# FFN down-projection tiles: weight conversions put in an explicit order and the tile loop run under a hand-fixed PE/Activation/DVE schedule

A Trainium2 kernel in Tile, reviewed for correctness before it was run.

## The reference

~~~python
import math
import jax, jax.numpy as jnp
from jax import lax
import numpy as np
D_MODEL = 1024
BATCH = 1
SEQ = 256
DEPTH = 2
CONV_WIDTH = D_MODEL
CONV_K = 3
POOL_WIDTH = D_MODEL
POOL_GROUPS = 4
POOL_WINDOWS = (2, 4, 8, 16)
N_HEADS = 16
N_KV_HEADS = 4
HEAD_DIM = D_MODEL // N_HEADS
WINDOW = 128
BLOCK = 128
N_BUCKETS = 32
MAX_DISTANCE = 128
N_BRANCHES = 3
D_FF = -(-8 * D_MODEL // (3 * 256)) * 256
EPS = 1e-6
NEG_INF = -1e30
Q_WIDTH = N_HEADS * HEAD_DIM
KV_WIDTH = N_KV_HEADS * HEAD_DIM
IN_SIZES = (CONV_WIDTH, CONV_WIDTH, CONV_WIDTH, POOL_WIDTH, Q_WIDTH, KV_WIDTH, KV_WIDTH,
            D_MODEL, D_MODEL, D_MODEL)
IN_TOTAL = sum(IN_SIZES)
kernel_name = "hybrid_conv_pool_swa_encoder"
def rms_norm(x, g):
    xf = x.astype(jnp.float32)
    y = xf * lax.rsqrt(jnp.mean(xf * xf, axis=-1, keepdims=True) + EPS)
    return (y * g.astype(jnp.float32)).astype(x.dtype)
def split_points():
    pts, acc = [], 0
    for s in IN_SIZES[:-1]:
        acc += s
        pts.append(acc)
    return pts
def t5_bucket(rel):
    half = N_BUCKETS // 2
    max_exact = half // 2
    ret = jnp.where(rel > 0, half, 0)
    n = jnp.abs(rel)
    nf = jnp.maximum(n, 1).astype(jnp.float32)
    large = max_exact + (jnp.log(nf / max_exact) / math.log(MAX_DISTANCE / max_exact)
                         * (half - max_exact)).astype(jnp.int32)
    large = jnp.minimum(large, half - 1)
    return ret + jnp.where(n < max_exact, n, large)
def short_conv_mixer(b_gate, c_gate, xin, conv_w, w_out):
    u = c_gate * xin
    y = lax.conv_general_dilated(u, conv_w, window_strides=(1,),
                                 padding=[(CONV_K // 2, CONV_K // 2)],
                                 dimension_numbers=("NWC", "WIO", "NWC"),
                                 feature_group_count=u.shape[-1])
    return (b_gate * y) @ w_out
def multiscale_pool_mixer(u, w_pool, pool_scale):
    B, S, W = u.shape
    cg = W // POOL_GROUPS
    uf = u.astype(jnp.float32).reshape(B, S, POOL_GROUPS, cg)
    cs = jnp.pad(jnp.cumsum(uf, axis=1), ((0, 0), (1, 0), (0, 0), (0, 0)))
    t = jnp.arange(S)
    outs = []
    for gi, w in enumerate(POOL_WINDOWS):
        lo = jnp.maximum(t - w // 2, 0)
        hi = jnp.minimum(t + (w - 1 - w // 2), S - 1)
        csg = cs[:, :, gi]
        s = jnp.take(csg, hi + 1, axis=1) - jnp.take(csg, lo, axis=1)
        cnt = (hi - lo + 1).astype(jnp.float32)[None, :, None]
        outs.append(s / cnt - uf[:, :, gi])
    p = jnp.stack(outs, axis=2).astype(u.dtype)
    y = jnp.einsum("bsgc,gcd->bsgd", p, w_pool).reshape(B, S, W)
    return y * pool_scale
def windowed_gqa(q, k, v, rel_bias, sink):
    B, S, _ = q.shape
    nb = S // BLOCK
    G = N_HEADS // N_KV_HEADS
    qb = q.reshape(B, nb, BLOCK, N_KV_HEADS, G, HEAD_DIM)
    pad = ((0, 0), (BLOCK, BLOCK), (0, 0))
    kp = jnp.pad(k, pad).reshape(B, nb + 2, BLOCK, N_KV_HEADS, HEAD_DIM)
    vp = jnp.pad(v, pad).reshape(B, nb + 2, BLOCK, N_KV_HEADS, HEAD_DIM)
    kb = jnp.concatenate([kp[:, :-2], kp[:, 1:-1], kp[:, 2:]], axis=2)
    vb = jnp.concatenate([vp[:, :-2], vp[:, 1:-1], vp[:, 2:]], axis=2)
    scores = jnp.einsum("bnqhgd,bnkhd->bhgnqk", qb, kb,
                        preferred_element_type=jnp.float32) * (HEAD_DIM ** -0.5)
    qi = jnp.arange(BLOCK)[:, None]
    kj = jnp.arange(3 * BLOCK)[None, :]
    rel = kj - BLOCK - qi
    bias = rel_bias[t5_bucket(rel)].astype(jnp.float32)
    bias = jnp.transpose(bias, (2, 0, 1)).reshape(N_KV_HEADS, G, 1, BLOCK, 3 * BLOCK)
    kabs = jnp.arange(nb)[:, None, None] * BLOCK + kj[None] - BLOCK
    valid = (jnp.abs(rel)[None] <= WINDOW) & (kabs >= 0) & (kabs < S)
    scores = jnp.where(valid, scores + bias, NEG_INF)
    sink_l = sink.astype(jnp.float32).reshape(N_KV_HEADS, G, 1, 1, 1)
    m = jnp.maximum(jnp.max(scores, axis=-1, keepdims=True), sink_l)
    p = jnp.exp(scores - m)
    denom = jnp.sum(p, axis=-1, keepdims=True) + jnp.exp(sink_l - m)
    p = (p / denom).astype(v.dtype)
    out = jnp.einsum("bhgnqk,bnkhd->bnqhgd", p, vb)
    return out.reshape(B, S, N_HEADS * HEAD_DIM)
def hybrid_layer(x, w_in, conv_w, w_a_out, w_pool, pool_scale, w_attn_out, sink, w_o,
                 g_mix, g_ffn, w_gu, w_down, rel_bias):
    h = rms_norm(x, g_mix)
    proj = h @ w_in
    b_a, c_a, x_a, u_p, q, k, v, ga, gp, gt = jnp.split(proj, split_points(), axis=-1)
    y_a = short_conv_mixer(b_a, c_a, x_a, conv_w, w_a_out)
    y_p = multiscale_pool_mixer(u_p, w_pool, pool_scale)
    y_t = windowed_gqa(q, k, v, rel_bias, sink) @ w_attn_out
    merged = jax.nn.sigmoid(ga) * y_a + jax.nn.sigmoid(gp) * y_p + jax.nn.sigmoid(gt) * y_t
    x = x + merged @ w_o
    h2 = rms_norm(x, g_ffn)
    gate, up = jnp.split(h2 @ w_gu, [D_FF], axis=-1)
    return x + (jax.nn.silu(gate) * up) @ w_down
def setup_inputs(seed: int = 0) -> dict:
    key = jax.random.key(seed)
    ks = jax.random.split(key, 16)
    nrm = lambda k, shape, scale: jax.random.normal(k, shape, jnp.float32) * scale
    cg = POOL_WIDTH // POOL_GROUPS
    return {
        "x": nrm(ks[0], (BATCH, SEQ, D_MODEL), 1.0),
        "w_in": nrm(ks[1], (DEPTH, D_MODEL, IN_TOTAL), D_MODEL ** -0.5),
        "conv_w": nrm(ks[2], (DEPTH, CONV_K, 1, CONV_WIDTH), CONV_K ** -0.5),
        "w_a_out": nrm(ks[3], (DEPTH, CONV_WIDTH, D_MODEL), CONV_WIDTH ** -0.5),
        "w_pool": nrm(ks[4], (DEPTH, POOL_GROUPS, cg, cg), cg ** -0.5),
        "pool_scale": 1.0 + nrm(ks[5], (DEPTH, POOL_WIDTH), 0.02),
        "w_attn_out": nrm(ks[6], (DEPTH, Q_WIDTH, D_MODEL), Q_WIDTH ** -0.5),
        "attn_sink": nrm(ks[7], (DEPTH, N_HEADS), 0.5),
        "w_o": nrm(ks[8], (DEPTH, D_MODEL, D_MODEL), D_MODEL ** -0.5),
        "g_mix": 1.0 + nrm(ks[9], (DEPTH, D_MODEL), 0.02),
        "g_ffn": 1.0 + nrm(ks[10], (DEPTH, D_MODEL), 0.02),
        "w_gu": nrm(ks[11], (DEPTH, D_MODEL, 2 * D_FF), D_MODEL ** -0.5),
        "w_down": nrm(ks[12], (DEPTH, D_FF, D_MODEL), D_FF ** -0.5),
        "rel_bias": nrm(ks[13], (N_BUCKETS, N_HEADS), 0.5),
        "g_final": 1.0 + nrm(ks[14], (D_MODEL,), 0.02),
    }
def reference(x, w_in, conv_w, w_a_out, w_pool, pool_scale, w_attn_out, attn_sink, w_o,
              g_mix, g_ffn, w_gu, w_down, rel_bias, g_final):
    for layer in range(DEPTH):
        x = hybrid_layer(x, w_in[layer], conv_w[layer], w_a_out[layer], w_pool[layer],
                         pool_scale[layer], w_attn_out[layer], attn_sink[layer], w_o[layer],
                         g_mix[layer], g_ffn[layer], w_gu[layer], w_down[layer], rel_bias)
    return rms_norm(x, g_final)
_drawn_inputs = setup_inputs
def setup_inputs(seed=0):
    import zlib
    import numpy as np
    out = dict(_drawn_inputs(seed))
    spreads = {}
    factors = {'pool_scale': 4.452,
     'attn_sink': 64.0,
     'g_ffn': 3.131,
     'g_final': 23.736,
     'rel_bias': 3.221}
    for name, (base, spread) in spreads.items():
        noise = np.random.default_rng([zlib.crc32(name.encode()), seed]).standard_normal(out[name].shape)
        drawn = base * np.exp(spread * noise) if base else spread * noise
        out[name] = __import__('jax').numpy.asarray(drawn.astype(out[name].dtype))
    for name, factor in factors.items():
        out[name] = (out[name] * factor).astype(out[name].dtype)
    return out
~~~

## The kernel before

This version passed the check below.

~~~python
import numpy as np
from contextlib import ExitStack
import concourse.bass as bass
import concourse.tile as tile
from concourse import mybir
from concourse._compat import with_exitstack
F32 = mybir.dt.float32
F32R = mybir.dt.float32r
AF = mybir.ActivationFunctionType
ALU = mybir.AluOpType
PSUM = bass.MemoryType.PSUM
DRAM = bass.MemoryType.DRAM
P = 128
D = 1024
T = 256
L = 2
KT = D // P
FT = 22
NQ = FT // 2
EPS = 1e-6
NEG = -1e30
CB, CC, CX, CU, CQ, CK, CV, CGA, CGP, CGT = 0, 8, 16, 24, 32, 40, 42, 44, 52, 60
CT = 16
HT = 8
HEADS = []
for _t in range(8):
    _p, _g = _t // 4, _t % 4
    HEADS += [4 * (2 * _p) + _g, 4 * (2 * _p + 1) + _g]
def slots():
    halves = [(k, part) for k in range(NQ - 2) for part in range(2)]
    out = {n: [] for n in range(4, SLOT0)}
    for i, n in enumerate(range(SLOT0, FT)):
        out[n] = [halves.pop(0) for _ in range(2 if i in DOUBLE else 1)]
    assert not halves
    return out
SLOT0 = 6
DOUBLE = (5, 11)
SLOTS = slots()
def plan_layer():
    out = []
    def inner(mat, ns, nk=KT):
        for n in ns:
            for k in range(nk):
                out.append((mat, k, n))
    def outer(mat, ns, nk=KT):
        for k in range(nk):
            for n in ns:
                out.append((mat, k, n))
    outer("in", (CK, CK + 1, CV, CV + 1))
    for q in range(2):
        inner("in", [CQ + 4 * q + j for j in range(4)])
    inner("in", [CGA + n for n in range(8)])
    for n in range(8):
        inner("in", (CC + n, CX + n, CB + n))
    inner("in", (CU, CU + 1))
    inner("a", range(8))
    for n in range(8):
        inner("in", (CGP + n, CGT + n))
        if n % 2 == 1 and n < 7:
            inner("in", (CU + n + 1, CU + n + 2))
        inner("t", (n,))
        out.extend(("pool", k, n) for k in range(2))
        if n >= 2:
            out.extend(("o", n - 2, m) for m in range(8))
    for j in range(4):
        out.extend(("o", k, m) for k in (6, 7) for m in (2 * j, 2 * j + 1))
    first, second = [("A", 0), ("B", 0)], [("C", 0), ("D", 0)]
    def down(forms, q):
        out.extend((f, q) for f, _ in forms)
    for q in range(NQ):
        ns = (2 * q, 2 * q + 1, FT + 2 * q, FT + 2 * q + 1)
        if q == 0:
            outer("gu", ns)
        elif q == 1:
            inner("gu", ns)
        else:
            for j in range(2):
                inner("gu", ns[j::2])
                for k, part in SLOTS[2 * q + j]:
                    down((first, second)[part], k)
    down(first + second, NQ - 2)
    down(first + second, NQ - 1)
    return out
def plan_all():
    chunks, jobs, where = [], [], {}
    pos, cur = 0, []
    for l in range(L):
        for key in plan_layer():
            if len(key) == 3:
                if len(cur) % HT == 0:
                    if not cur:
                        chunks.append(cur)
                    jobs.append((len(chunks) - 1, len(cur) // HT, pos))
                cur.append((l,) + key)
                if len(cur) == CT:
                    cur = []
                pos += 1
            else:
                assert not cur
                f, q = key
                if f == "A":
                    where[l, q] = len(chunks)
                    chunks.append((l, q))
                jobs.append((where[l, q], f, pos))
                pos += 2 if f == "B" else 4
    return chunks, jobs
CHUNKS, JOBS = plan_all()
NCH = len(CHUNKS)
FIRST = {}
for _c, _f, _p in JOBS:
    FIRST.setdefault(_c, _p)
@with_exitstack
def trunk(ctx, tc, wst, xT, chp, sinkb, rb, invc, gfin, ident_d, out):
    nc = tc.nc
    V, S, G, PE = nc.vector, nc.scalar, nc.gpsimd, nc.tensor
    const = ctx.enter_context(tc.tile_pool(name="const", bufs=1))
    dpool = ctx.enter_context(tc.tile_pool(name="dram", bufs=1, space=DRAM))
    wp = ctx.enter_context(tc.tile_pool(name="wp", bufs=3))
    act = ctx.enter_context(tc.tile_pool(name="act", bufs=1))
    tmp = ctx.enter_context(tc.tile_pool(name="tmp", bufs=2))
    psA = ctx.enter_context(tc.tile_pool(name="psA", bufs=4, space=PSUM))
    psB = ctx.enter_context(tc.tile_pool(name="psB", bufs=4, space=PSUM))
    uid = [0]
    def nm(s):
        uid[0] += 1
        return f"{s}{uid[0]}"
    raws, his, los, sums_ = {}, {}, {}, {}
    state = {"use": 0, "blk": 0, "dma": 0, "cv": 0, "ahead": 3 * HT}
    def dma_chunk(c):
        raw = wp.tile([P, CT * P], F32, name=f"raw{c}", tag="raw", bufs=3)
        if c < 2:
            for a, b, xa, xb in (((0, 4, 0, 1), (4, 8, 1, 2), (8, 16, 2, 4)), ((0, 8, 4, 6), (8, 16, 6, 8)))[c]:
                nc.sync.dma_start(raw[:, a * P:b * P], wst[c, :, a * P:b * P])
                nc.sync.dma_start(x[:, xa:xb], xT[:, xa:xb])
                if c == a == 0:
                    nc.sync.dma_start(ch, chp)
        else:
            nc.sync.dma_start(raw, wst[c])
            if isinstance(CHUNKS[c], tuple):
                t2 = act.tile([P, 4, T], F32, name=f"sumb{c}", tag="ya", bufs=4).rearrange("p a t -> p (a t)")
                nc.sync.dma_start(t2[:, 512:], wst[c, :, 1024:1536])
                sums_[c] = (None, t2)
        raws[c] = raw
    def convert(i):
        c, f, _ = JOBS[i]
        raw = raws[c]
        n = HT * P // 2 if f == "B" else HT * P
        if f in ("A", "B"):
            src = raw[:, 0:n] if f == "A" else raw[:, 2 * n:3 * n]
        elif f in ("C", "D"):
            src = sums_[c][f == "D"]
        else:
            src = raw[:, f * n:(f + 1) * n]
        if f in ("A", "C", "D"):
            hi, lo = (act.tile([P, 4, T], F32R, name=f"{k}{i}", tag="p" if f == "D" else "xz",
                               bufs=2 if f == "D" else 4).rearrange("p a t -> p (a t)") for k in ("hi", "lo"))
        elif f == "B":
            t = tmp.tile([P, HT * P], F32R, name=f"hl{i}", tag="bias", bufs=2)
            hi, lo = t[:, 0:n], t[:, n:2 * n]
        else:
            hi = wp.tile([P, HT * P], F32R, name=f"hi{i}", tag="hi", bufs=HB)
            lo = wp.tile([P, HT * P], F32R, name=f"lo{i}", tag="lo", bufs=HB)
        for a, b in (((0, 512), (512, 1024)) if i == 0 else ((0, n),)):
            S.activation(hi[:, a:b], src[:, a:b], AF.Copy)
            V.tensor_tensor(lo[:, a:b], src[:, a:b], hi[:, a:b].bitcast(F32), op=ALU.subtract)
        his[i], los[i] = hi, lo
        if f == "B":
            t = act.tile([P, 4, T], F32, name=f"sum{c}", tag="ya", bufs=4).rearrange("p a t -> p (a t)")
            b12 = raw[:, 3 * n:4 * n].unsqueeze(1).to_broadcast([P, 2, n])
            V.tensor_tensor(t.rearrange("p (a n) -> p a n", a=2),
                            raw[:, 0:2 * n].rearrange("p (a n) -> p a n", a=2), b12, op=ALU.add)
            t2 = sums_[c][1]
            V.tensor_tensor(t2[:, 0:n], t[:, 0:n], raw[:, n:2 * n], op=ALU.add)
            G.dma_start(t2[:, n:], t2[:, 0:n], accum_op=ALU.add)
            sums_[c] = (t, t2)
    def advance(pos, ahead=3 * HT):
        while state["dma"] < NCH and FIRST[state["dma"]] <= pos + 3 * CT - 1:
            dma_chunk(state["dma"])
            state["dma"] += 1
        while state["cv"] < len(JOBS) and JOBS[state["cv"]][2] <= pos + ahead:
            convert(state["cv"])
            state["cv"] += 1
    def take(key):
        if state["blk"] == 0:
            advance(JOBS[state["use"]][2], state["ahead"])
        c, h, _ = JOBS[state["use"]]
        i, j = state["use"], state["blk"]
        assert CHUNKS[c][h * HT + j] == key, (CHUNKS[c][h * HT + j], key)
        state["blk"] = (j + 1) % HT
        state["use"] += state["blk"] == 0
        return his[i][:, j * P:(j + 1) * P], los[i][:, j * P:(j + 1) * P]
    def take_forms(l, q, fs):
        out = []
        for f in fs:
            i = state["use"]
            advance(JOBS[i][2], state["ahead"])
            assert CHUNKS[JOBS[i][0]] == (l, q) and JOBS[i][1] == f and state["blk"] == 0
            state["use"] += 1
            for j in range(1 if f == "B" else 2):
                out.append((his[i][:, j * 512:(j + 1) * 512], los[i][:, j * 512:(j + 1) * 512]))
        return out
    def mm3(dst, key, xh, xl, start, stop, skip=False):
        wh, wl = take(key)
        PE.matmul(dst, wh, xh, start=start, stop=False, skip_group_check=skip)
        PE.matmul(dst, wh, xl, start=False, stop=False, skip_group_check=skip)
        last_mm[0] = PE.matmul(dst, wl, xh, start=False, stop=stop, skip_group_check=skip)
    last_mm = [None]
    def half(j):
        return slice(j * T, (j + 1) * T)
    warm = const.tile([P, T], F32R, name="warm")
    V.memset(warm.bitcast(F32), 0.0)
    epst = const.tile([P, 1], F32, name="epst")
    V.memset(epst, EPS)
    pre0 = const.tile([P, 1], F32, name="pre0")
    S.activation(pre0, epst, AF.Sqrt)
    wps = psA.tile([P, 2 * T], F32, name="wps", tag="A")
    for _ in range(WARM):
        PE.matmul(wps[:, :T], warm[:, :P], warm, start=True, stop=True)
    x = act.tile([P, KT, T], F32, name="x")
    ch = const.tile([P, L, 6, KT], F32, name="ch")
    dma_chunk(0)
    dma_chunk(1)
    dma_chunk(2)
    state["dma"] = 3
    rbt = const.tile([16, 32], F32, name="rbt")
    G.dma_start(rbt, rb)
    ones = const.tile([P, 1], F32, name="ones")
    V.memset(ones, 1.0)
    ident = const.tile([P, P], F32, name="ident")
    G.dma_start(ident, ident_d)
    ident2 = const.tile([P, 3 * P], F32R, name="ident2")
    G.memset(ident2.bitcast(F32), 0.0)
    G.tensor_copy(ident2[:, P:2 * P], ident)
    sk = const.tile([P, L, 16], F32, name="sk")
    G.dma_start(sk, sinkb)
    inv = const.tile([P, 4, 2, 8], F32, name="inv")
    G.dma_start(inv, invc)
    kk = [[act.tile([P, T], F32R, name=f"kk{v}{i}") for i in range(2)] for v in range(4)]
    for v in range(4):
        V.memset(kk[v][1].bitcast(F32), 0.0)
    ups = [act.tile([P, T + 16], F32, name=f"up{i}") for i in range(2)]
    for u in ups:
        V.memset(u, 0.0)
    vt = [act.tile([P, 2, 4, 64], F32R, name=f"vt{kt}") for kt in range(2)]
    stab = dpool.tile([16, 512], F32, name="stab")
    def build_bias():
        st = tmp.tile([16, 512], F32, name="st", tag="t2", bufs=8)
        G.memset(st, NEG)
        G.tensor_copy(st[:, 248:255], rbt[:, 17:24][:, ::-1])
        G.tensor_copy(st[:, 255:263], rbt[:, 0:8])
        for i, (a, b) in enumerate(RANGES):
            G.tensor_copy(st[:, 255 - b:256 - a], rbt[:, 24 + i:25 + i].to_broadcast([16, b - a + 1]))
            G.tensor_copy(st[:, 255 + a:256 + b], rbt[:, 8 + i:9 + i].to_broadcast([16, b - a + 1]))
        G.dma_start(stab, st)
    def load_bias(t):
        b = tmp.tile([P, HT * P], F32, name=nm("bias"), tag="bias", bufs=2)
        b = b[:, 0:768].rearrange("p (j k) -> p j k", j=2)
        v = stab[2 * t:2 * t + 2, 0:384]
        G.dma_start(b, bass.AP(tensor=v.tensor, offset=v.offset, ap=[[1, P], [512, 2], [1, 384]]))
        return b
    def split(dst_hi, dst_lo, src):
        S.activation(dst_hi, src, AF.Copy)
        V.tensor_tensor(dst_lo, src, dst_hi.bitcast(F32), op=ALU.subtract)
    def pair(pool, tag, bufs, name):
        t = pool.tile([P, 2, T], F32R, name=nm(name), tag=tag, bufs=bufs)
        return t[:, 0, :], t[:, 1, :]
    def xg_tiles(l, gi, j, st):
        for k in (2 * j, 2 * j + 1):
            g = ch[:, l, gi, k:k + 1]
            if k % 2 == 0:
                xgt = act.tile([P, 4, T], F32R, name=nm("xg"), tag="xz", bufs=4)
            h, lo = xgt[:, k % 2 * 2], xgt[:, k % 2 * 2 + 1]
            if j < XJ:
                V.tensor_scalar(h, x[:, k], g, None, op0=ALU.mult)
            else:
                S.activation(h, x[:, k], AF.Copy, scale=g)
            V.scalar_tensor_tensor(lo, x[:, k], g, h.bitcast(F32), op0=ALU.mult, op1=ALU.subtract)
            st["xg"].append((h, lo))
    def squares(j, st):
        sq = tmp.tile([P, 2, T], F32, name=nm("sq"), tag="t2", bufs=8)
        S.activation(sq, x[:, 2 * j:2 * j + 2], AF.Square)
        if j == 0:
            st["acc"] = sq
        else:
            G.tensor_tensor(st["acc"], st["acc"], sq, op=ALU.add)
        if j == 3:
            s1 = tmp.tile([P, T], F32, name=nm("s1"), tag="t1", bufs=T1)
            st["add"] = G.tensor_tensor(s1, st["acc"][:, 0], st["acc"][:, 1], op=ALU.add)
            st["sum"] = s1
    def preload(func, src, **kw):
        d = tmp.tile([P, 1], F32, name=nm("pre"), tag="pre", bufs=2)
        S.activation(d, src, func, **kw)
    def rsqrt(r, sd, ms):
        V.reciprocal(r, sd)
        V.tensor_tensor(ms, ms, r, op=ALU.mult)
        V.tensor_tensor(ms, ms, r, op=ALU.mult)
        V.tensor_scalar(ms, ms, -0.5, 1.5, op0=ALU.mult, op1=ALU.add)
        V.tensor_tensor(r, r, ms, op=ALU.mult)
    def norm_stats(st, func):
        ps = psA.tile([P, 2 * T], F32, name=nm("ps"), tag="A")
        for tb in range(2):
            PE.matmul(ps[:, tb:tb + 1], st["sum"][:, tb * P:(tb + 1) * P], ones, start=True, stop=True)
        q = tmp.tile([P, 8], F32, name=nm("nq"), tag="nq", bufs=2)
        S.activation(q[:, 0:2], ps[:, 0:2], AF.Sqrt, bias=epst, scale=1.0 / D)
        V.tensor_scalar(q[:, 2:4], ps[:, 0:2], 1.0 / D, EPS, op0=ALU.mult, op1=ALU.add)
        preload(func, q[:, 0:1])
        rsqrt(q[:, 4:6], q[:, 0:2], q[:, 2:4])
        rr = tmp.tile([P, 4], F32R, name=nm("rr"), tag="nr", bufs=2)
        V.tensor_copy(rr[:, 0:2], q[:, 4:6])
        V.tensor_tensor(rr[:, 2:4], q[:, 4:6], rr[:, 0:2].bitcast(F32), op=ALU.subtract)
        st["q"], st["ps"] = rr, ps
    def norm_rows(st):
        rr, ps = st["q"], st["ps"]
        for i in range(4):
            tb = i % 2
            PE.matmul(ps[:, T:], rr[:, i:i + 1].to_broadcast([P, P]), ident2[:, P - tb * P:3 * P - tb * P],
                      start=(i == 0), stop=(i == 3))
        r = tmp.tile([P, T], F32, name=nm("r"), tag="rbc", bufs=2)
        S.activation(r, ps[:, T:], AF.Copy)
        st["r"] = r
    def make_h(l, gi, st):
        hs = []
        for k in range(KT):
            f = tmp.tile([P, T], F32, name=nm("hf"), tag="t1", bufs=T1)
            g = ch[:, l, gi, k:k + 1]
            V.scalar_tensor_tensor(f, x[:, k], g, st["r"], op0=ALU.mult, op1=ALU.mult)
            h, lo = pair(act, "h", 8, "h")
            split(h, lo, f)
            hs.append((h, lo))
        return hs
    def bc2(r):
        return r.unsqueeze(1).to_broadcast([P, 2, T])
    def v2(ps):
        return ps.rearrange("p (j t) -> p j t", j=2)
    def newB(name="b"):
        return psB.tile([P, 2 * T], F32, name=nm(name), tag="B")
    def newA(name="a"):
        return psA.tile([P, 2 * T], F32, name=nm(name), tag="A")
    def quad_outer(l, mat, ns, xs, new):
        banks = [new(), new()]
        for k in range(KT):
            for i, n in enumerate(ns):
                mm3(banks[i // 2][:, half(i % 2)], (l, mat, k, n), xs[k][0], xs[k][1],
                    start=(k == 0 and i % 2 == 0), stop=(k == KT - 1), skip=True)
        return banks
    def ntile(l, mat, n, xs, dst, nk=KT, koff=0):
        for k in range(nk):
            mm3(dst, (l, mat, k, n), xs[koff + k][0], xs[koff + k][1], start=(k == 0), stop=(k == nk - 1))
    def att_scores(l, t, qs, st):
        bias = st["bias"].pop(t)
        ss = []
        for b in range(2):
            ps = newA("sc")
            cs = slice(b * P, (b + 1) * P)
            for j in range(2):
                kh, kl = kk[2 * (t // 4) + j]
                PE.matmul(ps[:, half(j)], qs[t][j][:, cs], kh, start=True, stop=False)
                PE.matmul(ps[:, half(j)], qs[t][j][:, cs], kl, start=False, stop=True)
            s = tmp.tile([P, 2, T], F32, name=nm("s"), tag="t2", bufs=8)
            sm = tmp.tile([P, 10], F32, name=nm("sm"), tag="sm", bufs=6)
            for j in range(2):
                V.tensor_tensor_reduce(s[:, j], ps[:, half(j)], bias[:, j, b * P:b * P + T], 1.0,
                                       sk[:, l, 2 * t + j:2 * t + j + 1], ALU.add, ALU.max, sm[:, j:j + 1])
            V.tensor_scalar(sm[:, 2:4], sm[:, 0:2], -1.0, None, op0=ALU.mult)
            V.tensor_tensor(sm[:, 4:6], sk[:, l, 2 * t:2 * t + 2], sm[:, 2:4], op=ALU.add)
            for j in range(2):
                S.activation(s[:, j], s[:, j], AF.Exp, bias=sm[:, 2 + j:3 + j], accum_out=sm[:, 6 + j:7 + j])
            S.activation(sm[:, 4:6], sm[:, 4:6], AF.Exp)
            V.tensor_tensor(sm[:, 6:8], sm[:, 6:8], sm[:, 4:6], op=ALU.add)
            V.reciprocal(sm[:, 8:10], sm[:, 6:8])
            for j in range(2):
                V.tensor_scalar(s[:, j], s[:, j], sm[:, 8 + j:9 + j], None, op0=ALU.mult)
            ss.append(s)
        st["s"][t] = ss
    def att_transpose(t, st):
        ss = st["s"].pop(t)
        pts = []
        for kt in range(2):
            ps = newA("pt")
            for j in range(2):
                for b in range(2):
                    PE.transpose(ps[:, j * T + b * P:j * T + (b + 1) * P], ss[b][:, j, kt * P:(kt + 1) * P], ident)
            ph = tmp.tile([P, 2 * T], F32R, name=nm("ph"), tag="t2", bufs=8)
            pl = tmp.tile([P, 2 * T], F32R, name=nm("pl"), tag="t2", bufs=8)
            split(ph, pl, ps)
            pts.append((ph, pl))
        st["pt"][t] = pts
    def att_pv(t, st):
        pts = st["pt"].pop(t)
        ps = newA("o")
        pr = t // 4
        for j in range(2):
            for kt in range(2):
                vv = vt[kt][:, pr, 2 * j:2 * j + 2].rearrange("p a d -> p (a d)")
                for i in range(2):
                    PE.matmul(ps[:, half(j)], vv, pts[kt][i][:, half(j)], start=(kt == i == 0), stop=(kt == i == 1))
        if t % 2 == 0:
            st["aot"] = act.tile([P, 4, T], F32R, name=nm("ao"), tag="q", bufs=5)
        h, lo = (st["aot"][:, 2 * (t % 2) + i] for i in range(2))
        f, o = t1("of"), t1("oo")
        for j in range(2):
            r, other = slice(64 * j, 64 * j + 64), slice(64 - 64 * j, 128 - 64 * j)
            S.activation(o[r], ps[other, half(j)], AF.Copy)
            V.tensor_tensor(f[r], o[r], ps[r, half(j)], op=ALU.add)
        split(h, lo, f)
        st["ao"][t] = (h, lo)
    def t1(name):
        return tmp.tile([P, T], F32, name=nm(name), tag="t1", bufs=T1)
    def mixer(l, st):
        xg = st["xg"]
        def kv_out():
            norm_rows(st)
            r = st["r"]
            for p in range(2):
                kf = t1("kf")
                V.tensor_tensor(kf[:, ::-1], kb[:, half(p)], r, op=ALU.mult)
                for j in range(2):
                    rr = slice(64 * j, 64 * j + 64)
                    other = slice(64 - 64 * j, 128 - 64 * j)
                    kh, kl = kk[2 * p + j]
                    split(kh[rr], kl[rr], kf[rr])
                    S.activation(kh[other], kf[rr], AF.Copy)
            vf = []
            for p in range(2):
                f = t1("vf")
                V.tensor_tensor(f[:, ::-1], vb[:, half(p)], r, op=ALU.mult)
                vf.append(f)
            return r, vf
        kb, vb = quad_outer(l, "in", (CK, CK + 1, CV, CV + 1), xg, newA)
        ast = {"s": {}, "pt": {}, "ao": {}, "bias": {t: load_bias(t) for t in range(2)}}
        if l:
            norm_stats(st, AF.Exp)
        qs = []
        for qd in range(2):
            banks = [newB(), newB()]
            for i in range(4):
                ntile(l, "in", CQ + 4 * qd + i, xg, banks[i // 2][:, half(i % 2)])
                if l == 0 and qd == 0 and i == 0:
                    with tc.issue_after(last_mm[0].ins):
                        norm_stats(st, AF.Exp)
                if qd == 0 and i == 1 - l:
                    with tc.issue_after(last_mm[0].ins):
                        r, vf = kv_out()
            for b in range(2):
                f = tmp.tile([P, 2, T], F32, name=nm("qf"), tag="t2", bufs=8)
                qt = act.tile([P, 4, T], F32R, name=nm("q"), tag="q", bufs=5)
                for j in range(2):
                    V.scalar_tensor_tensor(f[:, j], banks[b][:, half(j)], HEAD_SCALE, r, op0=ALU.mult, op1=ALU.mult)
                    qa, qb = qt[:, 2 * j], qt[:, 2 * j + 1]
                    for i, q in ((0, qa), (1, qb)):
                        rr, other = slice(64 * i, 64 * i + 64), slice(64 - 64 * i, 128 - 64 * i)
                        split(q[rr], q[other], f[rr, j])
                    qs.append((qa, qb))
            if qd == 0:
                for kt in range(2):
                    ps = newA("vp")
                    for p in range(2):
                        PE.transpose(ps[:, p * P:(p + 1) * P], vf[p][:, kt * P:(kt + 1) * P], ident)
                    vp = ps[:, :2 * P].rearrange("p (k j d) -> p k j d", k=2, j=2)
                    split(vt[kt][:, :, 0::3], vt[kt][:, :, 1:3], vp)
        steps = {}
        for t in range(8):
            for at, f in ((SC0 + int(SCD * t), att_scores), (SC0 + int(SCD * t) + TRD, att_transpose),
                          (SC0 + int(SCD * t) + PVD, att_pv)):
                steps.setdefault(at, []).append((f, t))
        clock = [0]
        def tick():
            for f, t in reversed(steps.pop(clock[0], [])):
                if f is att_scores:
                    f(l, t, qs, ast)
                    if t + 2 < 8:
                        ast["bias"][t + 2] = load_bias(t + 2)
                else:
                    f(t, ast)
            clock[0] += 1
        zs, yas, gas = [], [], []
        for n in range(8):
            if n % 2 == 0:
                b0 = newB()
            ntile(l, "in", CGA + n, xg, b0[:, half(n % 2)])
            tick()
            if n % 2 == 1:
                if n % 4 == 1:
                    gat = act.tile([P, 4, T], F32, name=nm("ga"), tag="ya", bufs=4)
                ga = gat[:, n % 4 - 1:n % 4 + 1]
                V.tensor_tensor(ga, v2(b0), bc2(r), op=ALU.mult)
                gas += [ga[:, 0], ga[:, 1]]
            if n == MH:
                hs = make_h(l, 0, st)
        for n in range(8):
            b0, b1 = newB(), newB()[:, half(0)]
            ntile(l, "in", CC + n, hs, b0[:, half(0)])
            tick()
            ntile(l, "in", CX + n, hs, b0[:, half(1)])
            tick()
            c, y, z = t1("c"), t1("y"), t1("z")
            S.activation(c, b0[:, half(0)], AF.Copy)
            V.tensor_tensor(c, c, b0[:, half(1)], op=ALU.mult)
            S.activation(y, c, AF.Copy, scale=ch[:, l, 3, n:n + 1])
            V.scalar_tensor_tensor(y[:, 1:], c[:, :T - 1], ch[:, l, 2, n:n + 1], y[:, 1:], op0=ALU.mult, op1=ALU.add)
            V.scalar_tensor_tensor(y[:, :T - 1], c[:, 1:], ch[:, l, 4, n:n + 1], y[:, :T - 1], op0=ALU.mult, op1=ALU.add)
            ntile(l, "in", CB + n, hs, b1)
            tick()
            V.tensor_tensor(z, y, b1, op=ALU.mult)
            if n % 2 == 0:
                zt = act.tile([P, 4, T], F32R, name=nm("z"), tag="xz", bufs=4)
            zh, zl = zt[:, n % 2 * 2], zt[:, n % 2 * 2 + 1]
            split(zh, zl, z)
            zs.append((zh, zl))
        def pool_mixer(n, bank, j):
            u = ups[n % 2]
            S.activation(u[:, 8:8 + T], bank[:, half(j)], AF.Copy)
            g = n // 2
            w = T + 16
            s = tmp.tile([P, w], F32, name=nm("ps2"), tag="pw", bufs=3)
            V.tensor_tensor(s[:, 1:w], u[:, 0:w - 1], u[:, 1:w], op=ALU.add)
            lo_, hi_ = 1, w
            for d in (1, 2, 4)[:g]:
                s2 = tmp.tile([P, w], F32, name=nm("ps2"), tag="pw", bufs=3)
                lo_, hi_ = lo_ + d, hi_ - d
                V.tensor_tensor(s2[:, lo_:hi_], s[:, lo_ - d:hi_ - d], s[:, lo_ + d:hi_ + d], op=ALU.add)
                s = s2
            e = bass.AP(tensor=s.tensor, offset=s.offset + 8, ap=[list(s.ap[0]), [T - 8, 2], [1, 8]])
            V.tensor_tensor(e, e, inv[:, g], op=ALU.mult)
            pf = t1("pf")
            V.scalar_tensor_tensor(pf, s[:, 8:8 + T], 1.0 / POOLW[g], u[:, 8:8 + T], op0=ALU.mult, op1=ALU.subtract)
            if n % 2 == 0:
                ppt[0] = act.tile([P, 4, T], F32R, name=nm("pp"), tag="p", bufs=2)
            ph, pl = ppt[0][:, n % 2 * 2], ppt[0][:, n % 2 * 2 + 1]
            split(ph, pl, pf)
            pps[n] = (ph, pl)
        pps, ppt = {}, [None]
        acc = None
        ms = {}
        def wo(k, ms_=range(8)):
            for m in ms_:
                mm3(acc[m // 2][:, half(m % 2)], (l, "o", k, m), ms[k][0], ms[k][1],
                    start=(k == 0 and m % 2 == 0), stop=(k == 7), skip=True)
        def pool_group(n):
            bu = newB()
            for j in range(2):
                ntile(l, "in", CU + n + j, hs, bu[:, half(j)])
                if n == 0:
                    tick()
            for j in range(2):
                pool_mixer(n + j, bu, j)
        pool_group(0)
        for n in range(8):
            if n % 2 == 0:
                b0 = newB()
            ntile(l, "a", n, zs, b0[:, half(n % 2)])
            tick()
            if n % 2 == 1:
                if n % 4 == 1:
                    yat = act.tile([P, 4, T], F32, name=nm("ya"), tag="ya", bufs=4)
                ya = yat[:, n % 4 - 1:n % 4 + 1]
                S.activation(ya, v2(b0), AF.Copy)
                yas += [ya[:, 0], ya[:, 1]]
        for n in range(8):
            b0, b1 = newB(), newB()
            bp, bt = b1[:, half(0)], b1[:, half(1)]
            sa = t1("sga")
            S.activation(sa, gas[n], AF.Sigmoid)
            V.tensor_tensor(sa, sa, yas[n], op=ALU.mult)
            ntile(l, "in", CGP + n, hs, b0[:, half(0)])
            ntile(l, "in", CGT + n, hs, b0[:, half(1)])
            sg = tmp.tile([P, 2, T], F32, name=nm("sg"), tag="t2", bufs=8)
            S.activation(sg, v2(b0), AF.Sigmoid)
            if n == 7:
                preload(AF.Sqrt, sg[:, 0, 0:1])
            if n == 0:
                while steps:
                    tick()
                acc = [newA("wo") for _ in range(4)]
            if n % 2 == 1 and n < 7:
                pool_group(n + 1)
            ntile(l, "t", n, [ast["ao"][t] for t in range(8)], bt)
            ntile(l, "pool", n, [pps[2 * (n // 2)], pps[2 * (n // 2) + 1]], bp, nk=2)
            mf = t1("mf")
            V.scalar_tensor_tensor(mf, bp, ch[:, l, 5, n:n + 1], sg[:, 0], op0=ALU.mult, op1=ALU.mult)
            V.tensor_tensor(sg[:, 1], sg[:, 1], bt, op=ALU.mult)
            V.tensor_tensor(mf, mf, sa, op=ALU.add)
            V.tensor_tensor(mf, mf, sg[:, 1], op=ALU.add)
            if n % 2 == 0:
                mt = act.tile([P, 4, T], F32R, name=nm("m"), tag="xz", bufs=4)
            mh, ml = mt[:, n % 2 * 2], mt[:, n % 2 * 2 + 1]
            split(mh, ml, mf)
            ms[n] = (mh, ml)
            if n >= 2:
                wo(n - 2)
        for j in range(4):
            wo(6, (2 * j, 2 * j + 1))
            wo(7, (2 * j, 2 * j + 1))
        return acc
    def add_x(acc, j):
        V.tensor_tensor(x[:, 2 * j:2 * j + 2], x[:, 2 * j:2 * j + 2], v2(acc[j]), op=ALU.add)
    def ffn(l, st):
        last = l == L - 1
        xg = st["xg"]
        M, fh = {}, {}
        hs = None
        def forms(q, F):
            F2 = newF()
            V.tensor_tensor(F2[:, 0], F[:, 1], F[:, 3], op=ALU.subtract)
            V.tensor_tensor(F2[:, 1], F2[:, 0], F[:, 0], op=ALU.subtract)
            V.tensor_tensor(F2[:, 2], F[:, 0], F[:, 1], op=ALU.subtract)
            V.tensor_tensor(F2[:, 3], F[:, 2], F2[:, 1], op=ALU.add)
            h = act.tile([P, 8, P], F32R, name=nm("fh"), tag="q", bufs=5)
            lo = act.tile([P, 8, P], F32R, name=nm("fl"), tag="q", bufs=5)
            split(h[:, 0:4], lo[:, 0:4], F)
            split(h[:, 4:8], lo[:, 4:8], F2)
            fh[q] = (h, lo)
        def prod(q, i, w):
            h, lo = fh[q]
            a = FORM[i]
            bank = M[i]
            first = q == 0 and not (last and i in (2, 3, 4, 5))
            PE.matmul(bank, h[:, a], w[0], start=first, stop=False, skip_group_check=True)
            PE.matmul(bank, h[:, a], w[1], start=False, stop=False, skip_group_check=True)
            PE.matmul(bank, lo[:, a], w[0], start=False, stop=(q == NQ - 1), skip_group_check=True)
        def down(q, part):
            if part == 0:
                w1, w3, w2 = take_forms(l, q, "AB")
                for i, w in ((1, w1), (3, w3), (2, w2)):
                    prod(q, i, w)
            else:
                w5, w7, w6, w4 = take_forms(l, q, "CD")
                for i, w in ((5, w5), (7, w7), (6, w6), (4, w4)):
                    prod(q, i, w)
        def newF():
            return tmp.tile([P, 4, P], F32, name=nm("F"), tag="t2", bufs=8)
        def gu(n, xs, dst):
            ntile(l, "gu", n, xs, dst)
        for q in range(2):
            ns = (2 * q, 2 * q + 1, FT + 2 * q, FT + 2 * q + 1)
            if q == 0:
                b0, b1 = quad_outer(l, "gu", ns, xg, newB)
                norm_stats(st, AF.Silu)
                nxt = [newB(), newB()]
                gu(2, xg, nxt[0][:, half(0)])
                with tc.issue_after(last_mm[0].ins):
                    norm_rows(st)
            else:
                b0, b1 = nxt
                for i in range(1, 4):
                    gu(ns[i], xg, nxt[i // 2][:, half(i % 2)])
            s = tmp.tile([P, 2, T], F32, name=nm("fs"), tag="t2", bufs=8)
            gs = tmp.tile([P, 2, T], F32, name=nm("gs"), tag="t2", bufs=8)
            V.tensor_tensor(gs, v2(b0), bc2(st["r"]), op=ALU.mult)
            S.activation(s, gs, AF.Silu)
            V.tensor_tensor(s, s, bc2(st["r"]), op=ALU.mult)
            F = newF()
            V.tensor_tensor(F.rearrange("p a t -> p (a t)"), s.rearrange("p j t -> p (j t)"), b1, op=ALU.mult)
            forms(q, F)
            if q == 0:
                hs = make_h(l, 1, st)
                if last:
                    d = tmp.tile([P, 4, P], F32, name=nm("xd"), tag="t2", bufs=8)
                    V.tensor_tensor(d, x[:, 4:8, 0:P], x[:, 4:8, P:T], op=ALU.subtract)
        for i in (1, 2, 3, 5):
            M[i] = newA(f"m{i}")
        G_ = newB("gu")
        for i in (7, 6, 4):
            M[i] = newB(f"m{i}")
        for q in range(2, NQ):
            F = newF()
            for j in range(2):
                n = 2 * q + j
                g_, u_ = G_[:, half(0)], G_[:, half(1)]
                gu(n, hs, g_)
                gu(FT + n, hs, u_)
                if last and n == 4:
                    for i, src in ((2, x[:, 0:4, 0:P]), (5, x[:, 4:8, P:T]), (4, x[:, 0:4, P:T]), (3, d)):
                        for k in range(4):
                            PE.matmul(M[i][:, k * P:(k + 1) * P], src[:, k], ident, start=(k == 0), stop=False,
                                      is_transpose=True, skip_group_check=True)
                s = t1("fs")
                S.activation(s, g_, AF.Silu)
                u = t1("fu")
                S.activation(u, u_, AF.Copy)
                if n == FT - 1:
                    preload(AF.Sqrt, s[:, 0:1], scale=0.0, bias=epst)
                V.tensor_tensor(F[:, 2 * j:2 * j + 2].rearrange("p a t -> p (a t)"), s, u, op=ALU.mult)
                if n >= SLOT0 - 1:
                    state["ahead"] = 0
                    use = state["use"]
                    later = [i for i in range(use, len(JOBS)) if isinstance(JOBS[i][1], int)]
                    if n >= FT - 2:
                        until = later[1] + 2 * len(SLOTS[FT - 1]) if n == FT - 2 else use
                    else:
                        until = later[3]
                    if n == FT - 1:
                        state["ahead"] = 3 * HT
                    advance(JOBS[until][2], 0)
                if j == 1:
                    forms(q, F)
                for k, part in SLOTS[n]:
                    down(k, part)
        down(NQ - 2, 0)
        down(NQ - 2, 1)
        q = NQ - 1
        w1, w3, w2, w5, w7, w6, w4 = take_forms(l, q, "ABCD")
        if last:
            g = act.tile([P, 4, T], F32, name="gf", tag="ya", bufs=4).rearrange("p a t -> p (a t)")
            G.dma_start(g, gfin)
            gf.extend((g[:, 0:512], g[:, 512:]))
        def c_tile(name):
            return tmp.tile([P, 512], F32, name=nm(name), tag="t2", bufs=8)
        def add(dst, a, b):
            V.tensor_tensor(dst, a, b, op=ALU.add)
            return dst
        def sub(dst, a, b):
            V.tensor_tensor(dst, a, b, op=ALU.subtract)
            return dst
        C = {}
        prod(q, 1, w1)
        prod(q, 6, w6)
        u1 = c_tile("u1")
        S.activation(u1, M[1], AF.Copy)
        u2 = add(c_tile("u2"), u1, M[6])
        prod(q, 7, w7)
        u3 = add(c_tile("u3"), u2, M[7])
        if last:
            prod(q, 5, w5)
            v = c_tile("v")
            sub(v, M[5], u2)
            C[1, 1] = sub(xn_tile(3), M[5], u3)
            prod(q, 3, w3)
            C[0, 1] = add(xn_tile(1), v, M[3])
            prod(q, 2, w2)
            C[0, 0] = add(xn_tile(0), u1, M[2])
            prod(q, 4, w4)
            C[1, 0] = (u3, M[4])
        else:
            prod(q, 4, w4)
            C[1, 0] = add(c_tile("c21"), u3, M[4])
            prod(q, 2, w2)
            C[0, 0] = add(c_tile("c11"), u1, M[2])
            prod(q, 5, w5)
            v = c_tile("v")
            sub(v, M[5], u2)
            C[1, 1] = sub(c_tile("c22"), M[5], u3)
            prod(q, 3, w3)
            C[0, 1] = add(c_tile("c12"), v, M[3])
            acc = []
            for j in range(4):
                ps = newB("xt")
                for tb in (1, 0):
                    for i in range(2):
                        c = 2 * (j % 2) + i
                        PE.transpose(ps[:, i * T + tb * P:i * T + (tb + 1) * P],
                                     C[tb, j // 2][:, c * P:(c + 1) * P], ident)
                acc.append(ps)
            return acc
        return C
    def xn_tile(i):
        return act.tile([P, 512], F32, name=f"xn{i}", tag="h", bufs=8)
    gf = []
    st = {"xg": []}
    for j in range(4):
        convert(j)
        xg_tiles(0, 0, j, st)
    state["cv"] = 4
    for j in range(4):
        squares(j, st)
    with tc.issue_after(st["add"].ins):
        build_bias()
    for l in range(L):
        acc = mixer(l, st)
        st = {"xg": []}
        for j in range(4):
            add_x(acc, j)
            xg_tiles(l, 1, j, st)
            squares(j, st)
        acc = ffn(l, st)
        st = {"xg": []}
        if l < L - 1:
            for j in range(4):
                add_x(acc, j)
                xg_tiles(l + 1, 0, j, st)
                squares(j, st)
        else:
            fms = [tmp.tile([P, 8], F32, name=nm("fm"), tag="sm", bufs=6) for _ in range(2)]
            def sums(tb):
                fm = fms[tb]
                for hh in (1, 0):
                    if tb == 1 and hh == 0:
                        y = xn_tile(2)
                        last_add[0] = V.tensor_tensor(y, acc[1, 0][0], acc[1, 0][1], op=ALU.add)
                    else:
                        y = acc[tb, hh]
                    xn[2 * tb + hh] = y
                    dump = tmp.tile([P, 512], F32, name=nm("dump"), tag="t2", bufs=8)
                    S.activation(dump, y, AF.Square, accum_out=fm[:, hh:hh + 1])
                    if hh == 1:
                        V.tensor_scalar(fm[:, 2:3], fm[:, 1:2], 1.0 / D, EPS, op0=ALU.mult, op1=ALU.add)
                        G.tensor_tensor(y, y, gf[hh], op=ALU.mult)
            def rstd(tb):
                fm = fms[tb]
                S.activation(fm[:, 3:4], fm[:, 0:1], AF.Sqrt, bias=fm[:, 2:3], scale=1.0 / D)
                V.scalar_tensor_tensor(fm[:, 4:5], fm[:, 0:1], 1.0 / D, fm[:, 2:3], op0=ALU.mult, op1=ALU.add)
                V.reciprocal(fm[:, 5:6], fm[:, 3:4])
                V.scalar_tensor_tensor(fm[:, 6:7], fm[:, 4:5], fm[:, 5:6], fm[:, 5:6], op0=ALU.mult, op1=ALU.mult)
                V.tensor_scalar(fm[:, 7:8], fm[:, 6:7], -0.5, 1.5, op0=ALU.mult, op1=ALU.add)
                V.tensor_tensor(fm[:, 5:6], fm[:, 5:6], fm[:, 7:8], op=ALU.mult)
            def store(tb, hh):
                y, r = xn[2 * tb + hh], fms[tb][:, 5:6]
                if hh == 1:
                    S.activation(y, y, AF.Copy, scale=r)
                else:
                    V.scalar_tensor_tensor(y, y, r, gf[hh], op0=ALU.mult, op1=ALU.mult)
                nc.sync.dma_start(out[tb * P:(tb + 1) * P, hh * 512:(hh + 1) * 512], y)
            last_add = [None]
            xn = [None] * 4
            sums(0)
            rstd(0)
            sums(1)
            with tc.issue_after(last_add[0].ins):
                store(0, 0)
            rstd(1)
            store(0, 1)
            store(1, 0)
            store(1, 1)
    assert state["use"] == len(JOBS)
FORM = {1: 0, 2: 2, 3: 7, 4: 3, 5: 4, 6: 5, 7: 6}
HB = 5
T1 = 8
HEAD_SCALE = 0.125
WARM = 21
MH = 1
XJ = 1
POOLW = (2, 4, 8, 16)
RANGES = ((8, 11), (12, 15), (16, 22), (23, 31), (32, 45), (46, 63), (64, 90), (91, 128))
SC0, SCD, TRD, PVD = 4, 4.3, 4, 6
def _constants():
    invc = np.zeros((P, 4, 2, 8), np.float32)
    t = np.arange(T)
    for g, w in enumerate(POOLW):
        cnt = np.minimum(t + (w - 1 - w // 2), T - 1) - np.maximum(t - w // 2, 0) + 1
        r = (w / cnt).astype(np.float32)
        invc[:, g, 0], invc[:, g, 1] = r[:8], r[-8:]
    return invc
def kernel(**inputs):
    import concourse.bacc as _bacc
    from concourse.bass_utils import run_bass_kernel_spmd as _run
    a = {k: np.asarray(v) for k, v in inputs.items()}
    perm = np.concatenate([np.arange(h * 64, h * 64 + 64) for h in HEADS])
    cols = np.arange(8704)
    cols[4096:5120] = 4096 + perm
    wst = np.empty((NCH, P, CT, P), a["w_in"].dtype)
    mats = [{"in": a["w_in"][l][:, cols], "a": a["w_a_out"][l], "t": a["w_attn_out"][l][perm], "o": a["w_o"][l],
             "gu": a["w_gu"][l]} for l in range(L)]
    for c, chunk in enumerate(CHUNKS):
        if isinstance(chunk, tuple):
            l, q = chunk
            w = a["w_down"][l][2 * q * P:2 * (q + 1) * P].reshape(2, P, 2, 512)
            wst[c] = np.stack([w[0, :, 0], w[1, :, 1], w[1, :, 0], w[0, :, 1]], 1).reshape(P, CT, P)
            continue
        for i, (l, mat, k, n) in enumerate(chunk):
            if mat == "pool":
                blk = a["w_pool"][l][n // 2, k * P:(k + 1) * P, (n % 2) * P:(n % 2 + 1) * P]
            else:
                blk = mats[l][mat][k * P:(k + 1) * P, n * P:(n + 1) * P]
            wst[c, :, i] = blk
    wst = wst.reshape(NCH, P, CT * P)
    xT = np.ascontiguousarray(a["x"][0].T.reshape(KT, P, T).transpose(1, 0, 2))
    chp = np.empty((P, L, 6, KT), a["g_mix"].dtype)
    for l in range(L):
        rows = [a["g_mix"][l], a["g_ffn"][l], a["conv_w"][l, 0, 0], a["conv_w"][l, 1, 0],
                a["conv_w"][l, 2, 0], a["pool_scale"][l]]
        for i, v in enumerate(rows):
            chp[:, l, i, :] = v.reshape(KT, P).T
    sinkb = np.ascontiguousarray(np.broadcast_to(a["attn_sink"][:, HEADS][None], (P, L, 16)))
    rb = np.ascontiguousarray(a["rel_bias"][:, HEADS].T)
    gfin = np.ascontiguousarray(np.broadcast_to(a["g_final"][None], (P, D)))
    invc = _constants()
    arrays = {"wst": wst, "xT": xT, "chp": chp, "sinkb": sinkb, "rb": rb,
              "invc": invc, "gfin": gfin, "ident": np.eye(P, dtype=np.float32)}
    nc = _bacc.Bacc("TRN2", target_bir_lowering=False, num_devices=1)
    aps = {k: nc.dram_tensor(k, v.shape, mybir.dt.from_np(v.dtype), kind="ExternalInput").ap()
           for k, v in arrays.items()}
    out = nc.dram_tensor("out", (T, D), F32, kind="ExternalOutput").ap()
    with tile.TileContext(nc) as tc:
        trunk(tc, aps["wst"], aps["xT"], aps["chp"], aps["sinkb"], aps["rb"],
              aps["invc"], aps["gfin"], aps["ident"], out)
    r = _run(nc, [arrays], core_ids=[0])
    return r.results[0]["out"].reshape(1, T, D)
~~~

## The change

The change takes the order of PE, Activation and DVE work in FFN tiles 5 to 21 away from the automatic scheduler and fixes it as written, through `tc.manual_schedule(engines=MANUAL)`. A new `tile_end` converts the weights for the coming tiles at the end of each tile. It issues the first conversion, then the gate-times-up product, then the remaining conversions, with "D" forms last because they wait for a DMA. The last chunk's C and D splits move to the `hi`/`lo` ring, and `advance` skips jobs already converted.

~~~diff
--- before.py
+++ after.py
@@ -150,9 +150,9 @@
         elif f in ("C", "D"):
             src = sums_[c][f == "D"]
         else:
             src = raw[:, f * n:(f + 1) * n]
-        if f in ("A", "C", "D"):
+        if f in ("A", "C", "D") and (f == "A" or CHUNKS[c][1] < NQ - 1):
             hi, lo = (act.tile([P, 4, T], F32R, name=f"{k}{i}", tag="p" if f == "D" else "xz",
                                bufs=2 if f == "D" else 4).rearrange("p a t -> p (a t)") for k in ("hi", "lo"))
         elif f == "B":
             t = tmp.tile([P, HT * P], F32R, name=f"hl{i}", tag="bias", bufs=2)
@@ -177,9 +177,10 @@
         while state["dma"] < NCH and FIRST[state["dma"]] <= pos + 3 * CT - 1:
             dma_chunk(state["dma"])
             state["dma"] += 1
         while state["cv"] < len(JOBS) and JOBS[state["cv"]][2] <= pos + ahead:
-            convert(state["cv"])
+            if state["cv"] not in his:
+                convert(state["cv"])
             state["cv"] += 1
     def take(key):
         if state["blk"] == 0:
             advance(JOBS[state["use"]][2], state["ahead"])
@@ -661,12 +662,41 @@
             M[i] = newA(f"m{i}")
         G_ = newB("gu")
         for i in (7, 6, 4):
             M[i] = newB(f"m{i}")
+        fs = []
+        def mult():
+            s, u, F, j = fs.pop()
+            V.tensor_tensor(F[:, 2 * j:2 * j + 2].rearrange("p a t -> p (a t)"), s, u, op=ALU.mult)
+        def tile_end(n):
+            use = state["use"]
+            advance(JOBS[use][2], -1)
+            state["ahead"] = 0
+            blocks = [i for i in range(use, len(JOBS)) if isinstance(JOBS[i][1], int)][:4]
+            if n == FT - 2:
+                blocks = blocks[:2]
+            if n < FT - 2:
+                todo = [i for i in range(use, blocks[3] + 1)]
+            elif n == FT - 2:
+                todo = list(range(use, blocks[1] + 1 + 2 * len(SLOTS[FT - 1])))
+            else:
+                todo = list(range(use, use + 2 * len(SLOTS[FT - 1]) + 6))
+            todo = [i for i in todo if i not in his]
+            todo.sort(key=lambda i: JOBS[i][1] == "D")
+            for x, i in enumerate(todo):
+                convert(i)
+                if x == 0:
+                    mult()
+            if n == FT - 1:
+                state["ahead"] = 3 * HT
+        region = None
         for q in range(2, NQ):
             F = newF()
             for j in range(2):
                 n = 2 * q + j
+                if n == SLOT0 - 1:
+                    region = tc.manual_schedule(engines=MANUAL)
+                    region.__enter__()
                 g_, u_ = G_[:, half(0)], G_[:, half(1)]
                 gu(n, hs, g_)
                 gu(FT + n, hs, u_)
                 if last and n == 4:
@@ -679,24 +709,19 @@
                 u = t1("fu")
                 S.activation(u, u_, AF.Copy)
                 if n == FT - 1:
                     preload(AF.Sqrt, s[:, 0:1], scale=0.0, bias=epst)
-                V.tensor_tensor(F[:, 2 * j:2 * j + 2].rearrange("p a t -> p (a t)"), s, u, op=ALU.mult)
+                fs.append((s, u, F, j))
                 if n >= SLOT0 - 1:
-                    state["ahead"] = 0
-                    use = state["use"]
-                    later = [i for i in range(use, len(JOBS)) if isinstance(JOBS[i][1], int)]
-                    if n >= FT - 2:
-                        until = later[1] + 2 * len(SLOTS[FT - 1]) if n == FT - 2 else use
-                    else:
-                        until = later[3]
-                    if n == FT - 1:
-                        state["ahead"] = 3 * HT
-                    advance(JOBS[until][2], 0)
+                    tile_end(n)
+                else:
+                    mult()
                 if j == 1:
                     forms(q, F)
                 for k, part in SLOTS[n]:
                     down(k, part)
+                if n == FT - 1:
+                    region.__exit__(None, None, None)
         down(NQ - 2, 0)
         down(NQ - 2, 1)
         q = NQ - 1
         w1, w3, w2, w5, w7, w6, w4 = take_forms(l, q, "ABCD")
@@ -823,8 +848,9 @@
             store(1, 1)
     assert state["use"] == len(JOBS)
 FORM = {1: 0, 2: 2, 3: 7, 4: 3, 5: 4, 6: 5, 7: 6}
 HB = 5
+MANUAL = {mybir.EngineType.PE, mybir.EngineType.Activation, mybir.EngineType.DVE}
 T1 = 8
 HEAD_SCALE = 0.125
 WARM = 21
 MH = 1
~~~

## The check

The check is the build for the chip, then a run in the instruction-level simulator with its race detector on. The run must end, and the outputs must be finite and agree with the reference within bounds. The ways it can end:

A. it passes
B. a data race: two accesses to the same memory (SBUF, PSUM or DRAM) that nothing orders, a PSUM bank conflict among them
C. a semaphore race: a wait that different increments can meet, or an increment or clear that is not ordered with a wait and can change what the wait sees
D. deadlock or hang: instructions wait on each other for ever, whether the build finds the cycle, the simulator stops, or the run times out
E. NaN or inf turns up in an output or on the way
F. wrong values: finite, but they differ from the reference by more than the check allows
G. a read of memory that was never written or still holds another tile's data, or an access out of bounds
H. the build refuses the kernel: no space, an operand or instruction that the hardware rules do not allow, or a check of the builder such as low-precision accumulation
I. the chip stops the program with an error

## The review, before the run

The main risk is slot rings. Inside the region a DVE or ACT instruction that waits for a slot holds back everything written after it on that engine. The Trainium skill's page "PSUM — Partial Sum Buffer" describes the ScalarE and VectorE queues as strict FIFO. Before the change, the scheduler could move ready work ahead of a blocked write. Each ring therefore has to work in code order.

**Bookkeeping, safe.**
- At tile n, `use` points past both gu jobs of n.
- For n = 5, `todo` is B0, gu7, gu29. For n = 6 it is C0, gu8, gu30, D0.
- At n = 20 it reaches C8 and D8. At n = 21 it adds A9, B9, C9, A10, B10, D9.
- `todo` is never empty, so `mult()` runs once per tile and `fs.pop()` gets the current entry.
- The loop variable `x` in `tile_end` is local and does not disturb the activation tile.
- `if state["cv"] not in his` prevents a second conversion.

**`hi`/`lo`, 5 slots, safe.** At tile n the last conversion is gu(FT+n+2), and it reuses the slot of gu(n), whose matmuls precede it in PE order. C10 and D10 are 1024 wide and fit these tiles.

**`xz`, 4 slots, safe.**
- A0 and C0 fill it.
- At n = 10, A3 waits for A2, whose products need only A2 and B2, both already converted.
- At n = 16, C6 waits for C5, and D5 was converted at n = 15.
- At n = 21, A10 waits for `down(9, 0)`, which PE executes after the region. This works provided the region exit is not a barrier.

**`p`, 2 slots, safe.** Each D waits for the previous D, whose consumer has its operands.

**PSUM `G_`, safe.** The next `gu` waits only for the Silu and Copy reads on ACT.

**`q`, 5 slots: does not close.** `forms` allocates two tiles per q, `h` and `lo`, both `tag="q", bufs=5`.
- `forms(0)` and `forms(1)` run before the region and hold four slots.
- `forms(2)` is at n = 5, inside the region, since it is entered at `n == SLOT0 - 1`. Its `h` takes the fifth slot. Its `lo`, first written by the DVE subtract in `split(h[:, 0:4], lo[:, 0:4], F)`, needs a sixth.
- The oldest holder is `fh[0]`. It is read by `down(0, 0)` at n = 6 and `down(0, 1)` at n = 7, because `SLOTS[6]` is (0,0) and `SLOTS[7]` is (0,1). It is released only when the PE finishes `down(0, 1)`.
- `down(0, 1)` needs C0 and D0. `tile_end(5)` stops at `blocks[3]`, which is gu29, so it does not convert them. `tile_end(6)` does.
- Their `lo` halves come from `V.tensor_tensor(lo[:, a:b], ...)` on DVE, written in code after `forms(2)`.

The cycle is as follows. DVE waits at `forms(2)`'s `lo` for `fh[0]` to be released. That release waits for PE `down(0, 1)`. PE waits for C0's `lo`, which sits behind the blocked DVE instruction.

PE can still do gu(6), `down(0, 0)` and gu(7), because A0, B0, gu7 and gu29 are converted before `forms(2)`. It then stops in the first product of `down(0, 1)`. No other engine can break the cycle.

The same overcommitment exists at `forms(3)`, whose `lo` waits for `fh[1]`, released at n = 9. The old version tolerated it because the scheduler could let later conversions pass the blocked `lo` write. `fh[2]` is not needed until n = 10.

**Races and numerics.** Slot and data dependencies are still tracked, the arithmetic is unchanged, and the job order for `take` and `take_forms` is intact. The `t2` accumulate DMA stays on the Pool queue and D still depends on it.

Least trustworthy place: `forms` under the fixed DVE order with `bufs=5` on tag `q`. The remaining doubt is whether `manual_schedule` truly fixes order or only biases it. If it fixes order, the slot cycle should be reported at build time.

A 10%, B 1%, C 1%, D 82%, E 1%, F 1%, G 1%, H 3%, I 0%.

Forecast: D.

## The result

The version deadlocked.

~~~text
DeadlockException: Deadlock detected!
Tile fl385_4559 (needed by I-4561, InstTensorTensor from kernel.py::264) is waiting for a slot of tag 'q' of pool 'act' (bufs=5); all of that tag's slots are held by fh346_4245, fh368_4391, fh384_4558, fl347_4246, fl369_4392.
Tile raw59_4745 (needed by I-4746, InstDMACopy from kernel.py::138) is waiting for a slot of tag 'raw' of pool 'wp' (bufs=3); all of that tag's slots are held by raw56_4535, raw57_4617, raw58_4647.
If the tiles on a line above must be live at the same time, raise bufs= for their tag or give some of them another tag.
  line 909, in kernel: with tile.TileContext(nc) as tc:
~~~

## The repair

A later version passed the same check. Against the failing version:

~~~diff
--- before.py
+++ after.py
@@ -664,6 +664,7 @@
         for i in (7, 6, 4):
             M[i] = newB(f"m{i}")
         fs = []
+        waiting, emitted = [], set()
         def mult():
             s, u, F, j = fs.pop()
             V.tensor_tensor(F[:, 2 * j:2 * j + 2].rearrange("p a t -> p (a t)"), s, u, op=ALU.mult)
@@ -677,7 +678,7 @@
             if n < FT - 2:
                 todo = [i for i in range(use, blocks[3] + 1)]
             elif n == FT - 2:
-                todo = list(range(use, blocks[1] + 1 + 2 * len(SLOTS[FT - 1])))
+                todo = list(range(use, blocks[1] + 1 + 2 * len(SLOTS[FT - 1]) + 2))
             else:
                 todo = list(range(use, use + 2 * len(SLOTS[FT - 1]) + 6))
             todo = [i for i in todo if i not in his]
@@ -716,10 +717,14 @@
                 else:
                     mult()
                 if j == 1:
-                    forms(q, F)
+                    waiting.append((q, F))
+                while waiting and (waiting[0][0] < 2 or (waiting[0][0] - 2, 1) in emitted):
+                    forms(*waiting.pop(0))
                 for k, part in SLOTS[n]:
                     down(k, part)
+                    emitted.add((k, part))
                 if n == FT - 1:
+                    forms(*waiting.pop(0))
                     region.__exit__(None, None, None)
         down(NQ - 2, 0)
         down(NQ - 2, 1)
~~~

## Which parts matter

Each of these was run through the same check:

- only the part of the repair at lines 667 to 667 (from `def mult():`) of the failing version: deadlocked, as before
- only the part of the repair at lines 680 to 680 (from `todo = list(range(use, blocks[1] + 1 + 2 * len(SLOTS[FT - 1])))`) of the failing version: deadlocked, as before
- the repair without its part at lines 680 to 680 (from `todo = list(range(use, blocks[1] + 1 + 2 * len(SLOTS[FT - 1])))`) of the failing version: passed the check
- the repair without its part at lines 719 to 723 (from `forms(q, F)`) of the failing version: deadlocked, as before

## Why

**The lines.** `forms` writes two tiles of a five-slot ring per call: `h` and `lo`, both `tag="q", bufs=5`. The new region `tc.manual_schedule(engines=MANUAL)` opens at `n == SLOT0 - 1`, which is n = 5. `forms(q, F)` is still called at every `j == 1`, directly after `tile_end(n)`.

**Which trip.** The name counter gives it.
- In layer 0, `forms(0)` draws `fh346` and `fl347`.
- `make_h` takes sixteen numbers, 348 to 363. Then `fs`, `gs`, `F` and the `F2` inside `forms` follow, so `forms(1)` draws `fh368` and `fl369`.
- Eight banks take 370 to 377, `F` takes 378, two tiles of `fs` and `fu` take 379 to 382, and `F2` takes 383.
- `fh384` and `fl385` therefore belong to `forms(2)` at n = 5. In the last layer the `xd` tile would shift this count by one.

**Order in code.**
1. Tile 5: `tile_end(5)` converts B0, gu7 and gu29. A0 is already converted.
2. Tile 5: `forms(2)` follows. Its `h` takes the fifth slot, and the subtract that first writes `lo` is the waiter, I-4561.
3. Tile 6: `tile_end(6)` converts C0, gu8, gu30 and D0, then `down(0, 0)` runs.
4. Tile 7: `down(0, 1)` is the last reader of `fh346` and `fl347`.

The waiter comes first, and the read that would free a holder comes later. PE can reach `down(0, 1)`, but its second matmul there needs C0's `lo`. DVE writes that tile, and in the fixed order DVE stands at step 2. DVE waits for PE, and PE waits for DVE.

**The second line of the message is a consequence.** The mixer fills chunks 0 to 46, so chunk 56 holds gu8 and gu30, both converted in `tile_end(6)`. `raw56` cannot be released, so `raw59` cannot load.

**Why the earlier version passed.** It called `forms` at the same place with the same ring. The scheduler could let C0's conversion pass the blocked subtract.

**The repair.** `waiting` queues each `(q, F)`. The loop calls `forms` only once `(waiting[0][0] - 2, 1) in emitted`. The `forms(*waiting.pop(0))` at `n == FT - 1` emits the last one.
- `forms(2)` moves to n = 8, after `down(0, 1)` at n = 7 and still before its first use, `down(2, 0)` at n = 10.
- `forms(3)` moves to n = 10, after `down(1, 1)` at n = 9.
- In general, when `forms(q)` asks for its second slot, everything that frees `fh[q - 2]` already stands earlier in the code. The cycle is removed, not hidden.

**What the runs decide.**
- The repair without the line at 680 passed, and that line alone deadlocked. Converting two more jobs at tile 20 has nothing to do with the fault.
- Without lines 719 to 723 it deadlocked.
- The declaration at 667 alone deadlocked. It only supplies the names that 719 to 723 use.
- Within the loop, `waiting[0][0] < 2` is never true, since q starts at 2.

**Not settled.** No run tried a larger `bufs` for `q`, or a `MANUAL` without DVE. How `manual_schedule` treats order is inferred from the deadlock and the passing repair.

## On a chip

The build stopped with the exception, so no program reached a chip. Had this order been emitted with its waits, DVE and PE would wait on each other and the kernel would hang, because the skill page "PSUM — Partial Sum Buffer" describes VectorE's queue as strict FIFO and PE completes matmuls in issue order. No run above shows this.

## The review in hindsight

The review was right, in both letter and mechanism. The deciding step was to count tag `q` against its five slots in code order: "`forms(0)` and `forms(1)` run before the region and hold four slots", then `forms(2)`'s `lo` "needs a sixth".

It then placed the release of `fh[0]` in `down(0, 1)` at n = 7. It placed the conversion which that call needs in `tile_end(6)`, behind the blocked subtract on the same engine. The tool's waiter and five holders are exactly these tiles.

Its stated doubt was "whether `manual_schedule` truly fixes order or only biases it". That was the right thing to leave open; the deadlock and the passing repair point to a fixed order. Its remark that `fh[2]` "is not needed until n = 10" also points at the room the repair uses. It did not predict the second waiter, `raw59`, but that follows from the same stall and changes nothing. No real flaw shows.

## What to carry to other kernels

When a change takes ordering away from a scheduler, recount every slot ring in code order, including rings whose lines the diff does not touch. For each first write that needs a reused slot, find the last read that frees it. Then check that everything this read needs from the writing engine, directly or through other engines, stands earlier than the write. A ring that was over-subscribed but worked under free reordering can deadlock once the order is fixed; here, moving the write after the freeing read cured it without another slot.
